# Reordering of the mixer schedule: FoX query/key norms interleaved with the RWKV inverse levels, last projections moved later

A Trainium2 kernel in raw Bass, reviewed for correctness before it was run.

## The reference

~~~python
import jax, jax.numpy as jnp
from jax import lax
import numpy as np
D_MODEL = 1024
BATCH = 1
SEQ = 256
DEPTH = 1
PLE_DIM = 256
HEAD_DIM = 64
FOX_HEADS = 8
RWKV_HEADS = 8
FOX_WIDTH = FOX_HEADS * HEAD_DIM
RWKV_WIDTH = RWKV_HEADS * HEAD_DIM
MIX_WIDTH = FOX_WIDTH + RWKV_WIDTH
Q_BLOCK = 128
DECAY_LORA = 64
ICLR_LORA = 64
GATE_LORA = 128
FOX_IN = 4 * FOX_WIDTH + FOX_HEADS
RWKV_IN = 3 * RWKV_WIDTH + DECAY_LORA + ICLR_LORA + GATE_LORA
IN_WIDTH = FOX_IN + RWKV_IN
FOX_SPLIT_IDX = (FOX_WIDTH, 2 * FOX_WIDTH, 3 * FOX_WIDTH, 4 * FOX_WIDTH)
RWKV_SPLIT_IDX = (RWKV_WIDTH, 2 * RWKV_WIDTH, 3 * RWKV_WIDTH,
                  3 * RWKV_WIDTH + DECAY_LORA, 3 * RWKV_WIDTH + DECAY_LORA + ICLR_LORA)
N_EXPERTS = 32
TOP_K = 4
EXPERT_FF = 1024
SWIGLU_LIMIT = 7.0
SWIGLU_ALPHA = 1.702
MOE_BLOCK = 256
NORM_EPS = 1e-6
GN_EPS = 64e-5
kernel_name = "fox_rwkv7_hybrid_moe_ple_block"
def rmsnorm(x, g):
    xf = x.astype(jnp.float32)
    y = xf * lax.rsqrt(jnp.mean(xf * xf, axis=-1, keepdims=True) + NORM_EPS)
    return (y * g.astype(jnp.float32)).astype(x.dtype)
def token_shift(z):
    return jnp.pad(z[:, :-1], ((0, 0), (1, 0), (0, 0)))
def fox_attention(q, k, v, log_f):
    B, S, H, Dh = q.shape
    nblk = S // Q_BLOCK
    c = jnp.cumsum(log_f, axis=1)
    c_keys = c.transpose(0, 2, 1)
    qb = q.reshape(B, nblk, Q_BLOCK, H, Dh).transpose(1, 0, 2, 3, 4)
    cb = c.reshape(B, nblk, Q_BLOCK, H).transpose(1, 0, 3, 2)
    kpos = jnp.arange(S)
    scale = HEAD_DIM ** -0.5
    def block(args):
        i, q_i, c_i = args
        s = jnp.einsum('bqhd,bkhd->bhqk', q_i, k, preferred_element_type=jnp.float32) * scale
        s = s + (c_i[..., :, None] - c_keys[..., None, :])
        qpos = i * Q_BLOCK + jnp.arange(Q_BLOCK)
        s = jnp.where(kpos[None, :] <= qpos[:, None], s, -jnp.inf)
        pr = jax.nn.softmax(s, axis=-1)
        return jnp.einsum('bhqk,bkhd->bqhd', pr.astype(v.dtype), v)
    out = lax.map(block, (jnp.arange(nblk), qb, cb))
    return out.transpose(1, 0, 2, 3, 4).reshape(B, S, H, Dh)
def rwkv7_recurrence(r, w, k, v, a, b):
    B, S, H, N = r.shape
    def step(state, inp):
        r_t, w_t, k_t, v_t, a_t, b_t = inp
        sa = jnp.einsum('bhvk,bhk->bhv', state, a_t)
        state = (state * w_t[:, :, None, :] + sa[..., None] * b_t[:, :, None, :]
                 + v_t[..., None] * k_t[:, :, None, :])
        return state, jnp.einsum('bhvk,bhk->bhv', state, r_t)
    xs = tuple(t.transpose(1, 0, 2, 3) for t in (r, w, k, v, a, b))
    _, y = lax.scan(step, jnp.zeros((B, H, N, N), jnp.float32), xs)
    return y.transpose(1, 0, 2, 3)
def rwkv7_time_mix(z_all, mu, w0, w2, a0, a2, g2, k_k, k_a, r_k, ln_w, ln_b):
    B, S, _ = z_all.shape
    f32 = jnp.float32
    z = (z_all + (token_shift(z_all) - z_all) * mu).astype(f32)
    r, k, v, zw, za, zg = jnp.split(z, RWKV_SPLIT_IDX, axis=-1)
    w_log = -jax.nn.softplus(-(w0.astype(f32) + jnp.tanh(zw) @ w2.astype(f32))) - 0.5
    decay = jnp.exp(-jnp.exp(w_log))
    a = jax.nn.sigmoid(a0.astype(f32) + za @ a2.astype(f32))
    g = jax.nn.sigmoid(zg) @ g2.astype(f32)
    heads = lambda t: t.reshape(B, S, RWKV_HEADS, HEAD_DIM)
    kk = heads(k * k_k.astype(f32))
    kk = kk / jnp.maximum(jnp.sqrt(jnp.sum(kk * kk, axis=-1, keepdims=True)), 1e-12)
    k = k * (1.0 + (a - 1.0) * k_a.astype(f32))
    rh, kh, vh, ah = heads(r), heads(k), heads(v), heads(a)
    y = rwkv7_recurrence(rh, heads(decay), kh, vh, -kk, kk * ah)
    mean = jnp.mean(y, axis=-1, keepdims=True)
    var = jnp.mean(jnp.square(y - mean), axis=-1, keepdims=True)
    y = ((y - mean) * lax.rsqrt(var + GN_EPS)).reshape(B, S, RWKV_WIDTH)
    y = y * ln_w.astype(f32) + ln_b.astype(f32)
    bonus = jnp.sum(rh * kh * r_k.astype(f32), axis=-1, keepdims=True) * vh
    y = (y + bonus.reshape(B, S, RWKV_WIDTH)) * g
    return y.astype(z_all.dtype)
def moe_ffn(h, w_router, b_router, w_gu, b_gu, w_down, b_down):
    B, S, D = h.shape
    xt = h.reshape(-1, D)
    N = xt.shape[0]
    NK = N * TOP_K
    logits = (xt @ w_router).astype(jnp.float32) + b_router.astype(jnp.float32)
    top_val, top_idx = lax.top_k(logits, TOP_K)
    gates = jax.nn.softmax(top_val, axis=-1)
    flat_e = top_idx.reshape(-1)
    flat_tok = jnp.arange(NK) // TOP_K
    order = jnp.argsort(flat_e)
    e_sorted, tok_sorted, g_sorted = flat_e[order], flat_tok[order], gates.reshape(-1)[order]
    counts = jnp.bincount(flat_e, length=N_EXPERTS)
    group_start = jnp.cumsum(counts) - counts
    padded = ((counts + MOE_BLOCK - 1) // MOE_BLOCK) * MOE_BLOCK
    pad_end = jnp.cumsum(padded)
    pad_start = pad_end - padded
    dest = pad_start[e_sorted] + (jnp.arange(NK) - group_start[e_sorted])
    n_blocks = -(-NK // MOE_BLOCK) + N_EXPERTS
    P = n_blocks * MOE_BLOCK
    pad_tok = jnp.full((P,), N, jnp.int32).at[dest].set(tok_sorted.astype(jnp.int32))
    pad_gate = jnp.zeros((P,), jnp.float32).at[dest].set(g_sorted)
    block_e = jnp.clip(jnp.searchsorted(pad_end, jnp.arange(n_blocks) * MOE_BLOCK, side='right'),
                       0, N_EXPERTS - 1)
    def expert_block(args):
        idx, gt, e = args
        xb = jnp.take(xt, idx, axis=0, mode='fill', fill_value=0)
        hh = (xb @ w_gu[e] + b_gu[e]).astype(jnp.float32)
        glu = jnp.minimum(hh[:, :EXPERT_FF], SWIGLU_LIMIT)
        lin = jnp.clip(hh[:, EXPERT_FF:], -SWIGLU_LIMIT, SWIGLU_LIMIT)
        act = (glu * jax.nn.sigmoid(SWIGLU_ALPHA * glu) * (lin + 1.0)).astype(xt.dtype)
        return (act @ w_down[e] + b_down[e]).astype(jnp.float32) * gt[:, None]
    y_pad = lax.map(expert_block, (pad_tok.reshape(n_blocks, MOE_BLOCK),
                                   pad_gate.reshape(n_blocks, MOE_BLOCK), block_e))
    out = jnp.zeros((N, D), jnp.float32).at[pad_tok].add(y_pad.reshape(P, D), mode='drop')
    return out.astype(h.dtype).reshape(B, S, D)
def setup_inputs(seed: int = 0) -> dict:
    key = jax.random.key(seed)
    ks = iter(jax.random.split(key, 40))
    L = DEPTH
    f32 = jnp.float32
    def nrm(shape, scale):
        return jax.random.normal(next(ks), shape, f32) * scale
    def gain(shape):
        return 1.0 + nrm(shape, 0.05)
    def unif(shape, lo, hi):
        return jax.random.uniform(next(ks), shape, f32, minval=lo, maxval=hi)
    return {
        "x": nrm((BATCH, SEQ, D_MODEL), 1.0),
        "p": nrm((DEPTH, BATCH, SEQ, PLE_DIM), 1.0),
        "mix_norm": gain((L, D_MODEL)),
        "w_in": nrm((L, D_MODEL, IN_WIDTH), D_MODEL ** -0.5),
        "fox_f_bias": unif((L, FOX_HEADS), 1.0, 5.0),
        "fox_q_norm": gain((L, HEAD_DIM)),
        "fox_k_norm": gain((L, HEAD_DIM)),
        "rwkv_mu": unif((L, RWKV_IN), 0.0, 1.0),
        "rwkv_w0": unif((L, RWKV_WIDTH), -6.5, -1.5),
        "rwkv_w2": nrm((L, DECAY_LORA, RWKV_WIDTH), 0.1),
        "rwkv_a0": nrm((L, RWKV_WIDTH), 0.1),
        "rwkv_a2": nrm((L, ICLR_LORA, RWKV_WIDTH), 0.1),
        "rwkv_g2": nrm((L, GATE_LORA, RWKV_WIDTH), GATE_LORA ** -0.5),
        "rwkv_k_k": 0.85 + nrm((L, RWKV_WIDTH), 0.02),
        "rwkv_k_a": 1.0 + nrm((L, RWKV_WIDTH), 0.02),
        "rwkv_r_k": nrm((L, RWKV_HEADS, HEAD_DIM), 0.1),
        "rwkv_ln_w": gain((L, RWKV_WIDTH)),
        "rwkv_ln_b": nrm((L, RWKV_WIDTH), 0.01),
        "w_out": nrm((L, MIX_WIDTH, D_MODEL), MIX_WIDTH ** -0.5),
        "moe_norm": gain((L, D_MODEL)),
        "w_router": nrm((L, D_MODEL, N_EXPERTS), D_MODEL ** -0.5),
        "b_router": nrm((L, N_EXPERTS), 0.01),
        "w_gu": nrm((L, N_EXPERTS, D_MODEL, 2 * EXPERT_FF), D_MODEL ** -0.5),
        "b_gu": nrm((L, N_EXPERTS, 2 * EXPERT_FF), 0.01),
        "w_down": nrm((L, N_EXPERTS, EXPERT_FF, D_MODEL), EXPERT_FF ** -0.5),
        "b_down": nrm((L, N_EXPERTS, D_MODEL), 0.01),
        "ple_norm": gain((L, D_MODEL)),
        "w_ple_gate": nrm((L, D_MODEL, D_MODEL), D_MODEL ** -0.5),
        "w_ple_proj": nrm((L, PLE_DIM, D_MODEL), PLE_DIM ** -0.5),
        "final_norm": gain((D_MODEL,)),
    }
def reference(x, p, mix_norm, w_in, fox_f_bias, fox_q_norm, fox_k_norm, rwkv_mu, rwkv_w0, rwkv_w2,
              rwkv_a0, rwkv_a2, rwkv_g2, rwkv_k_k, rwkv_k_a, rwkv_r_k, rwkv_ln_w, rwkv_ln_b, w_out,
              moe_norm, w_router, b_router, w_gu, b_gu, w_down, b_down, ple_norm, w_ple_gate,
              w_ple_proj, final_norm):
    B, S, _ = x.shape
    for i in range(DEPTH):
        h = rmsnorm(x, mix_norm[i])
        z = h @ w_in[i]
        z_fox, z_rwkv = z[..., :FOX_IN], z[..., FOX_IN:]
        fq, fk, fv, fog, ff = jnp.split(z_fox, FOX_SPLIT_IDX, axis=-1)
        hd = lambda t: t.reshape(B, S, FOX_HEADS, HEAD_DIM)
        q = rmsnorm(hd(fq), fox_q_norm[i])
        k = rmsnorm(hd(fk), fox_k_norm[i])
        log_f = jax.nn.log_sigmoid(ff.astype(jnp.float32) + fox_f_bias[i].astype(jnp.float32))
        fox_out = fox_attention(q, k, hd(fv), log_f).reshape(B, S, FOX_WIDTH) * jax.nn.sigmoid(fog)
        rwkv_out = rwkv7_time_mix(z_rwkv, rwkv_mu[i], rwkv_w0[i], rwkv_w2[i], rwkv_a0[i], rwkv_a2[i],
                                  rwkv_g2[i], rwkv_k_k[i], rwkv_k_a[i], rwkv_r_k[i],
                                  rwkv_ln_w[i], rwkv_ln_b[i])
        x = x + jnp.concatenate([fox_out, rwkv_out], axis=-1) @ w_out[i]
        x = x + moe_ffn(rmsnorm(x, moe_norm[i]), w_router[i], b_router[i], w_gu[i], b_gu[i],
                        w_down[i], b_down[i])
        gate = jax.nn.sigmoid(rmsnorm(x, ple_norm[i]) @ w_ple_gate[i])
        x = x + gate * (p[i] @ w_ple_proj[i])
    return rmsnorm(x, final_norm)
_drawn_inputs = setup_inputs
def setup_inputs(seed=0):
    import zlib
    import numpy as np
    out = dict(_drawn_inputs(seed))
    spreads = {}
    factors = {'fox_q_norm': 3.666,
     'fox_k_norm': 3.784,
     'rwkv_k_k': 2.892,
     'rwkv_ln_b': 4.426,
     'b_gu': 8.0,
     'b_down': 8.0,
     'ple_norm': 6.95}
    for name, (base, spread) in spreads.items():
        noise = np.random.default_rng([zlib.crc32(name.encode()), seed]).standard_normal(out[name].shape)
        drawn = base * np.exp(spread * noise) if base else spread * noise
        out[name] = __import__('jax').numpy.asarray(drawn.astype(out[name].dtype))
    for name, factor in factors.items():
        out[name] = (out[name] * factor).astype(out[name].dtype)
    return out
~~~

## The kernel before

This version passed the check below.

Parts that the change does not touch are left out, as marked.

~~~python
from contextlib import ExitStack
import concourse.bass as bass
from concourse import mybir
F32 = mybir.dt.float32
F16 = mybir.dt.float16
I32 = mybir.dt.int32
ALU = mybir.AluOpType
ACT = mybir.ActivationFunctionType
AX = mybir.AxisListType
P = 128
D = 1024
SEQ = 256
TB = SEQ // P
KD = D // P
PLE = 256
HD = 64
NHEAD = 8
NJ = NHEAD * HD // P
CH = 64
NC = SEQ // CH
NE = 32
TOPK = 4
FF = 1024
KF = FF // P
LIMIT = 7.0
SALPHA = 1.702
EPS = 1e-6
GN_EPS = 64e-5
DECAY = 0.6065306597126334
SLOTS = 64
NCH = SEQ // SLOTS
NITEM = NE + SEQ * TOPK // SLOTS
IW = NITEM + 1
NSLOT = 6
NRAW = 3
WSCALE = 64.0
MARKS = 3
PW = 512
FAR = 1000.0
FOXW, RW0 = NHEAD * HD, 4 * NHEAD * HD + NHEAD
ZP = [(RW0 + 3 * FOXW, 256), (RW0 + FOXW, PW), (RW0, PW), (RW0 + 2 * FOXW, PW),
      (0, PW), (FOXW, PW), (3 * FOXW, PW), (2 * FOXW, PW)]
NPRE = len(ZP) + 2
Z_PIECE = [0] * 2 + [1] * 4 + [2] * 4 + [3] * 4 + [4] * 4 + [5] * 4 + [6] * 4
NZ = len(Z_PIECE)
N_SHIFT = 14
Z_DONE = [2, 6, 10, 14, 18, 22, 26, NZ + 3]
def layout(spec):
    at, out = 0, {}
    for name, n in spec:
        out[name] = (at, at + n)
        at += n
    return out, at
CONST, NCONST = layout([("ident", P), ("blk", P), ("inclT", CH), ("strictT", CH), ("m0", CH)]
                       + [(f"m{k}T", CH) for k in range(6)]
                       + [("eye", CH), ("causal", 3 * P), ("reset", SEQ), ("tri", P), ("ones", SEQ),
                          ("iota_s", 2 * SLOTS), ("delta", NHEAD), ("iota_i", IW), ("thr", 1), ("eval", 1),
                          ("far", P)])
PARAM, NPARAM = layout([("mix", KD), ("moe", KD), ("ple", KD), ("mu", N_SHIFT), ("w0", NJ), ("a0", NJ), ("k_k", NJ),
                        ("k_a", NJ), ("r_k", NJ), ("ln_w", NJ), ("ln_b", NJ), ("qn", 1), ("kn", 1), ("fb", 1)])
LEVELS = range(1, 6)
_heads = iter([("sc", 0), ("sc", 1)]
              + [x for h in range(NHEAD) for x in [("pt", h), ("o", h)] + [("sc", h + 2)] * (h + 2 < NHEAD)])
def take(n):
    return [x for _, x in zip(range(n), _heads)]
MIX_ORDER = [("vp", 0), ("z", 18), ("bp", 0), ("z", 19), ("kp", 0), ("z", 20), ("ma", 0), ("z", 21), ("mk", 0),
             ("z", 22), ("aa", 0), ("z", 23), ("zh", 24), ("q", 1), ("z", 24), ("t", 1), ("tt", 1),
             ("zh", 25), ("q", 2), ("z", 25), ("t", 2), ("tt", 2), ("zh", 26), ("q", 3), ("z", 26), ("t", 3), ("tt", 3),
             ("zh", 27), ("q", 4), ("z", 27), ("t", 4), ("tt", 4), ("zh", 28), ("q", 5), ("z", 28), ("tt", 5),
             ("qss", 0), ("x", 0), ("u", 0), ("kss", 0), ("d", 0), ("y", 0)]
for _c in range(1, NC):
    MIX_ORDER += take(1) + [("x", _c)] + take(1) + [("u", _c)] + take(2) + [("d", _c)] + take(1 + _c % 2)
    MIX_ORDER += [("y", _c)] + take(2)
MIX_ORDER += take(99)
PE_STEPS = ([f"hT{k}" for k in range(KD)] + ["z0", "z1"] + [f"z{n}" for n in range(2, 6)] + ["uwua"]
            + [f"z{n}" for n in range(6, 10)] + ["g", "ssk"] + [f"z{n}" for n in range(10, 18)] + ["bn"])
PE_STEPS += [f"{kind}{n}" for kind, n in MIX_ORDER if kind != "zh"]
PE_STEPS += ["mean", "var", "xo0", "xo1", "xo2", "xo3"] + [f"h2T{k}" for k in range(KD)]
PE_STEPS += ["logits", "rank", "rrT", "grT", "count", "pos", "ri", "gi", "ei"]
ON_VECTOR = {"ma": ["at"], "mk": ["mk"], "aa": ["aa", "mq1"], "z": [], "vp": [], "bp": [], "kp": [],
             "qss": ["qn", "ksqf"], "kss": ["kn", "ck0", "ck1"], "x": [], "y": []}
ON_SCALAR = {"vp": ["vp"], "bp": ["bp"], "kp": ["kp"], "qss": ["qrs"], "kss": ["krs"]}
mixv, mixa = [], []
for kind, n in MIX_ORDER:
    mixv += ON_VECTOR.get(kind, [])
    mixa += ON_SCALAR.get(kind, [])
    if kind == "z":
        mixa += [f"z{n}"]
        mixv += ["ffabs"] * (n == NZ) + ["fc", "qsq"] * (n == NZ + 2)
        mixa += ["ffe", "ffl"] * (n == NZ)
    elif kind == "q":
        mixv += [f"mq{n + 1}"] * (n < 5)
        mixa += [f"q{n}"]
    elif kind in ("t", "tt"):
        mixv += [f"{kind}{n}"]
    elif kind == "sc":
        mixv += [f"mx{n}"] + [f"ck{n + 2}"] * (n + 2 < NHEAD)
        mixa += [f"p{n}"]
    elif kind == "pt":
        mixv += [f"pr{n}"]
        mixa += [f"pt{n}"]
    elif kind == "o":
        mixv += [f"o{n}"] * (n % 2)
    elif kind == "u":
        mixv += [f"u{n}"]
    elif kind == "d":
        mixv += [f"s{n}"]
    elif kind in ("x", "y"):
        mixa += [f"{kind}{n}"]
DVE_STEPS = (["init", "rstd0", "hn0", "rstd1", "hn1"] + [f"hT{k}" for k in range(0, KD, 2)]
             + [f"sh{n}" for n in range(6)] + ["ksq", "scan"] + [f"sh{n}" for n in range(6, 10)] + ["kmax", "kk", "bprod"]
             + [f"sh{n}" for n in range(10, 14)] + ["tildes"]
             + mixv + ["cent", "vsq", "mix"] + [f"xo{g}" for g in range(4)]
             + [f"h2T{k}" for k in range(0, KD, 2)] + ["rs2", "h2"]
             + ["lg", "sel", "gr", "rr", "rrT", "valid", "oh", "tabs"])
ACT_STEPS = (["ssq0", "sd0", "ssq1", "sd1"] + [f"hT{k}" for k in range(1, KD, 2)]
             + [f"z{n}" for n in range(6)] + ["lz", "swaa"] + [f"z{n}" for n in range(6, 10)] + ["nk", "exps", "g"]
             + [f"z{n}" for n in range(10, 18)] + mixa
             + ["gsd"] + [f"h2T{k}" for k in range(1, KD, 2)] + ["ssq2", "sd2", "hh", "lex", "grT"])
def fox_rwkv7_moe_ple(nc, t, out):
    with ExitStack() as ctx:
        def sb(name, shape, dt=F32):
            return ctx.enter_context(nc.sbuf_tensor(name, shape, dt))
        def sem(name):
            return ctx.enter_context(nc.semaphore(name))
        PS = ctx.enter_context(nc.psum_tensor("PS", [P, 8, 512], F32))
        PSF = PS[:, :, :].rearrange("p b n -> p (b n)")
        ring = sb("ring", [P, NSLOT, KD * PW])
        con = sb("con", [P, NCONST])
        prm = sb("prm", [P, NPARAM])
        xq = sb("xq", [P, TB * D])
        hT = sb("hT", [P, KD, SEQ])
        B = sb("B", [P, 15, D])
        FG = sb("FG", [P, NJ, SEQ])
        FV = sb("FV", [P, TB, FOXW])
        rz = sb("rz", [P, 4, SEQ + 4])
        LZ = sb("LZ", [P, 2, SEQ])
# ... lines 138 to 141 left out
        S = sb("S", [P, 2, NJ * HD])
        XU = sb("XU", [P, 2, NJ * HD])
        WC = sb("WC", [P, NJ * NC])
        col = sb("col", [P, 32])
        epsc = sb("epsc", [P, 4])
        EI = sb("EI", [1, 64], I32)
        RI = sb("RI", [P, IW, TB])
        GI = sb("GI", [P, IW, TB])
# ... lines 150 to 164 left out
        def two(b):
            return PSF[:, b * 512:b * 512 + 1024]
        xs = xq[:, :].rearrange("p (b d) -> p b d", b=TB)
        QT = xq[:, 0:D].rearrange("p (j t) -> p j t", j=NJ)
        KT = xq[:, D:2 * D].rearrange("p (j t) -> p j t", j=NJ)
        hn = B[:, 0:2, :]
        AR = B[:, 10:12, :].rearrange("p a n -> p (a n)").rearrange("p (g s c) -> p g s c", g=16, s=2)
        rzf = rz[:, :, :].rearrange("p a b -> p (a b)")[:, 0:1024]
        att = rz[:, :, :].rearrange("p a b -> p (a b)")[:, 0:768].rearrange("p (s n) -> p s n", s=2)
        lzf = LZ[:, :, :].rearrange("p a b -> p (a b)")[:, 0:384]
# ... lines 175 to 189 left out
        HH = half(B[:, 12, :]).rearrange("p (b d) -> p b d", b=TB)
        HL = half(B[:, 13, :]).rearrange("p (b d) -> p b d", b=TB)
        xh, xl, ah, al = (half(fv2[:, a:a + 256]) for a in (0, 256, 512, 768))
        PM = half(rzf[:, 0:TB * SLOTS // 2]).rearrange("p (b t) -> p b t", b=TB)
        PG = rzf[:, 128:128 + 2 * TB * SLOTS].rearrange("p (b t) -> p b t", b=TB)
        GTs = rzf[:, 512:768]
        ysb = B[:, 11, 0:512]
        zpad = B[:, 11, 512:1024]
        CQ, CK, CKh = lora[:, 0:SEQ], lora[:, SEQ:2 * SEQ], lora[:, 2 * SEQ:3 * SEQ]
        tmp8 = rzf[0:8, 0:768].rearrange("p (s t) -> p s t", s=3)
        R = fv2[:, 0:24 * NE].rearrange("p (s e) -> p s e", e=NE)
        RRT, GRT = lora[:, 0:SEQ], lora[:, SEQ:2 * SEQ]
        SEL4 = lora[:, 2 * SEQ:3 * SEQ].rearrange("p (b n) -> p b n", b=TB)
        OH = lora[:, 768:768 + IW]
        TOP = lora[:, 832:848].rearrange("p (b n) -> p b n", b=TB)
        GTEQ = LZ[:, 0, 0:192]
# ... lines 206 to 216 left out
        s_dve = sem("vector_steps_done")
        s_act = sem("scalar_steps_done")
        s_vl = sem("vector_op_done")
        s_al = sem("scalar_op_done")
# ... lines 221 to 240 left out
        pe_at = value(PE_STEPS)
        dve_at, act_at = value(DVE_STEPS), value(ACT_STEPS)
        TPE_STEPS = ["t0", "t1", "pp"] + [f"gate{g}" for g in range(4)]
        TDVE_STEPS = ["x30", "x31", "hT0", "hT1", "rstd"]
        TACT_STEPS = ["hT0", "ssq0", "hT1", "ssq1", "sd"]
# ... lines 246 to 248 left out
        tpe_at, tdve_at, tact_at = value(TPE_STEPS), value(TDVE_STEPS), value(TACT_STEPS)
        tables = {"dve": (DVE_STEPS, s_dve), "act": (ACT_STEPS, s_act), "pe": (PE_STEPS, s_pe),
                  "tdve": (TDVE_STEPS, s_tdve), "tact": (TACT_STEPS, s_tact), "tpe": (TPE_STEPS, s_tpe)}
        done = dict.fromkeys(tables, 0)
# ... lines 253 to 259 left out
        def _(sp):
# ... lines 261 to 273 left out
            for n, slot, before in ((6, 0, 1), (7, 1, 5), (8, 4, 17), (9, 5, 21)):
                sp.wait_ge(s_pe, pe_at[f"z{before}"])
                src = t[f"wz{n}"] if n < len(ZP) else t["wo"][n - len(ZP)]
                sp.dma_start(ring[:, slot, :], src).then_inc(s_slot[slot], 16)
            for q, before in ((0, 25), (1, NZ + 2), (2, 9)):
                sp.wait_ge(s_pe, pe_at[f"z{before}"])
                sp.dma_start(ring[:, q, :], t["we"][0, q]).then_inc(s_slot[q], 16)
            sp.wait_ge(s_pe, pe_at[f"sc{NHEAD - 1}"])
            sp.dma_start(xq[:, :], t["x"]).then_inc(s_x2, 16)
            sp.wait_ge(s_dve, dve_at[f"o{NHEAD - 1}"])
            sp.dma_start(bT.rearrange("p e n -> p (e n)"), t["bT"]).then_inc(s_bt, 16)
# ... lines 285 to 303 left out
            last_item = sp.value_load(EI[0:1, NITEM + 1:NITEM + 2], min_val=NE - 1, max_val=NITEM - 1)
            with sp.Fori(0, last_item) as i:
                e = sp.value_load(EI[0:1, bass.ds(i + 1, 1)], min_val=0, max_val=NE - 1)
                for q in range(6):
                    sp.wait_ge(s_lo, 6 * i + (q + 4))
                    sp.dma_start(ring[:, q % NRAW, :], t["we"][bass.ds(e, 1), q, :, :].rearrange("a p n -> (a p) n"))\
                        .then_inc(s_slot[q % NRAW], 16)
            for g in range(4):
                b, q = g // 2, g % 2
                cols = slice(q * PW, (q + 1) * PW)
                sp.wait_ge(s_tdve, tdve_at[f"out{g}"])
                sp.dma_start(out[:, b, cols], xs[:, b, cols]).then_inc(s_out, 16)
            sp.wait_ge(s_out, 16 * 4)
        @block.tensor
        def _(pe):
            def fin(mm, name):
                finish(mm, "pe", name)
            ident = c_("ident")
            blk = c_("blk")
            pe.wait_ge(s_in, 32)
            for b in range(TB):
                pe.wait_ge(s_dve, dve_at[f"hn{b}"])
                for k in range(KD):
                    mm = pe.transpose(PS[:, k, b * P:(b + 1) * P], hn[:, b, k * P:(k + 1) * P], ident)
                    if b == TB - 1:
                        fin(mm, f"hT{k}")
            pe.wait_ge(s_act, act_at[f"hT{KD - 1}"])
            pe.wait_ge(s_dve, dve_at[f"hT{KD - 2}"])
            def z(n, halves=(0, 1)):
                if n >= 4 and 0 in halves:
                    pe.wait_ge(s_act, act_at[f"z{n - 4}"])
                piece = Z_PIECE[n] if n < NZ else 7
                first = n >= NZ or n == 0 or Z_PIECE[n - 1] != piece
                if first and n != NZ:
                    pe.wait_ge(s_slot[piece % NSLOT], 16 * (piece // NSLOT + 1))
                if n == NZ:
                    pe.wait_ge(s_aux, 64)
                width = ZP[piece][1]
                w = ring[:, piece % NSLOT, 0:KD * width].rearrange("p (k c) -> p k c", k=KD)
                at = (n - Z_PIECE.index(piece)) * P if n < NZ else 0
                for k in range(4 * halves[0], 4 * halves[-1] + 4):
                    flags = dict(start=(k == 0), stop=(k == KD - 1))
                    if n < NZ:
                        mm = pe.matmul(bank(n % 4, SEQ), w[:, k, at:at + P], hT[:, k, :], **flags)
                    elif n == NZ:
                        mm = pe.matmul(PS[0:NHEAD, n % 4, 0:SEQ], wff[:, k, :], hT[:, k, :], **flags)
                    else:
                        b = n - NZ - 1
                        mm = pe.matmul(bank(n % 4), hT[:, k, b * P:(b + 1) * P], w[:, k, :], **flags)
                if 1 in halves:
                    fin(mm, f"z{n}")
            def sums(b0, src, name):
                for j in range(NJ):
                    mm = pe.matmul(PS[:, b0 + j // 2, (j % 2) * SEQ:(j % 2 + 1) * SEQ], blk, src[:, j, :],
                                   start=True, stop=True)
                fin(mm, name)
            for n in range(6):
                z(n)
            pe.wait_ge(s_act, act_at["lz"])
            pe.wait_ge(s_aux, 64)
            for j in range(NJ):
                cols = slice((j % 2) * SEQ, (j % 2 + 1) * SEQ)
                pe.matmul(PS[:, 4 + j // 2, cols], lora[0:64, j * P:(j + 1) * P], LZ[0:64, 0, :], start=True, stop=True)
# ... lines 367 to 369 left out
            for n in range(6, 10):
                z(n)
            pe.wait_ge(s_act, act_at["swaa"])
            for j in range(NJ):
                mm = pe.matmul(PS[:, 4 + j // 2, (j % 2) * SEQ:(j % 2 + 1) * SEQ],
# ... lines 375 to 380 left out
            pe.wait_ge(s_dve, dve_at["bprod"])
            pe.wait_ge(s_act, act_at["nk"])
            sums(6, b4(7), "bn")
            def per_head(b0, lhs, rhs, n=CH):
                for g in range(16):
                    for h2 in range(2):
                        rows = slice(64 * h2, 64 * h2 + 64)
                        f = PSF[rows, b0 * 512 + g * n:b0 * 512 + (g + 1) * n]
                        mm = pe.matmul(f, lhs(rows, g), rhs(rows, g), start=True, stop=True)
                return mm
            def eye(rows, g):
                return con[rows, CONST["ident"][0] + rows.start:CONST["ident"][0] + rows.stop]
            def blocks(i):
                return lambda rows, g: b16(i)[rows, g, :]
            pe.wait_ge(s_dve, dve_at["tildes"])
            pe.wait_ge(s_act, act_at["g"])
            def ar(rows, g):
                return AR[rows, g, :, :].rearrange("p s c -> p (s c)")
            def matrices(kind):
                if kind == "vp":
                    fin(per_head(4, blocks(2), eye), "vp0")
                elif kind == "bp":
                    fin(per_head(6, blocks(4), eye), "bp0")
                elif kind == "kp":
                    pe.wait_ge(s_act, act_at["vp"])
                    fin(per_head(4, blocks(1), eye), "kp0")
                elif kind == "ma":
                    pe.wait_ge(s_act, act_at["kp"])
                    fin(per_head(4, blocks(4), ar, 2 * CH), "ma0")
                elif kind == "mk":
                    pe.wait_ge(s_dve, dve_at["at"])
                    fin(per_head(4, blocks(1), ar, 2 * CH), "mk0")
                elif kind == "aa":
                    pe.wait_ge(s_dve, dve_at["mk"])
                    fin(per_head(4, lambda rows, g: AR[rows, g, 0, :], blocks(4)), "aa0")
                elif kind == "qss":
                    pe.wait_ge(s_dve, dve_at["qsq"])
                    pe.wait_ge(s_act, act_at[f"z{NZ + 2}"])
                    sums(0, rzf.rearrange("p (j t) -> p j t", j=NJ), "qss0")
                elif kind == "kss":
                    pe.wait_ge(s_dve, dve_at["ksqf"])
                    sums(2, rzf.rearrange("p (j t) -> p j t", j=NJ), "kss0")
            def level(kind, k):
                if kind == "q":
                    pe.wait_ge(s_dve, dve_at[f"tt{k - 1}" if k > 1 else "mq1"])
                    fin(per_head(4, blocks(1), blocks(8)), f"q{k}")
                elif kind == "t":
                    pe.wait_ge(s_act, act_at[f"q{k}"])
                    fin(per_head(6, blocks(14), blocks(4)), f"t{k}")
                else:
                    pe.wait_ge(s_act, act_at[f"q{k}"])
                    fin(per_head(4, blocks(4), blocks(14)), f"tt{k}")
            def head(kind, h):
                j, rows = h // 2, slice(64 * (h % 2), 64 * (h % 2) + 64)
                dec = slice(rows.start, rows.start + 40)
                if kind == "sc":
                    pe.wait_ge(s_dve, dve_at[f"ck{h}"])
                    for b in range(TB):
                        o = PS[:, h % 2, b * P:(2 * b + 1) * P]
                        n = (b + 1) * P
                        pe.matmul(o, QT[rows, j, b * P:(b + 1) * P], KT[rows, j, 0:n], start=True, stop=False)
                        mm = pe.matmul(o, CQ[dec, b * P:(b + 1) * P], CKh[dec, 0:n], start=False, stop=True)
                elif kind == "pt":
                    pe.wait_ge(s_dve, dve_at[f"pr{h}"])
                    for i in range(3):
                        mm = pe.transpose(PS[:, 2, i * P:(i + 1) * P], att[:, h % 2, i * P:(i + 1) * P], ident)
                else:
                    pe.wait_ge(s_act, act_at[f"pt{h}"])
                    if h % 2 == 0 and h >= 2:
                        pe.wait_ge(s_dve, dve_at[f"o{h - 1}"])
                    v = slice(h * HD, (h + 1) * HD)
# ... lines 452 to 455 left out
            def state(kind, c):
# ... lines 457 to 477 left out
                elif kind == "u":
                    pe.wait_ge(s_act, act_at[f"x{c}"])
                    mm = both(5, [(blk_(14), of(XU, 0))])
                elif kind == "d":
                    pe.wait_ge(s_dve, dve_at[f"u{c}"])
                    mm = both(7, [(blk_(6), of(XU, 1)), (blk_(7), blk_(3))])
                else:
                    if c:
                        pe.wait_ge(s_act, act_at[f"y{c - 1}"])
                    mm = both(6, [(of(S, c % 2), ar_(1)), (of(XU, 1), blk_(12)), (blk_(3), blk_(13))])
                fin(mm, f"{kind}{c}")
            for kind, n in MIX_ORDER:
                if kind == "zh":
                    z(n, halves=(0,))
                elif kind == "z":
                    z(n, halves=(1,) if ("zh", n) in MIX_ORDER else (0, 1))
                elif kind in ("q", "t", "tt"):
                    level(kind, n)
# ... lines 496 to 501 left out
            def w_out(g, first):
# ... lines 503 to 507 left out
                return mm
            pe.wait_ge(s_act, act_at[f"y{NC - 1}"])
            sums(4, b4(8), "mean")
            pe.wait_ge(s_dve, dve_at[f"o{NHEAD - 1}"])
# ... lines 512 to 523 left out
            for k in range(KD):
                if k >= 4:
                    if k % 2:
                        pe.wait_ge(s_act, act_at[f"h2T{k - 4}"])
                    else:
                        pe.wait_ge(s_dve, dve_at[f"h2T{k - 4}"])
                for b in range(TB):
                    mm = pe.transpose(PS[:, 4 + k % 4, b * P:(b + 1) * P], xs[:, b, k * P:(k + 1) * P], ident)
                fin(mm, f"h2T{k}")
            pe.wait_ge(s_act, act_at[f"h2T{KD - 1}"])
            pe.wait_ge(s_dve, dve_at[f"h2T{KD - 2}"])
            for b in range(TB):
# ... lines 536 to 557 left out
            pe.wait_ge(s_dve, dve_at["oh"])
            pe.wait_ge(s_act, act_at["grT"])
            for b in range(TB):
                mm = pe.matmul(PS[:, 6, b * 64:b * 64 + IW], RRT[:, b * P:(b + 1) * P], OH, start=True, stop=True)
# ... lines 562 to 668 left out
        def _(pool):
            pool.wait_ge(s_act, act_at["hh"])
            pool.tensor_tensor(HL, H2, HH, ALU.subtract).then_inc(s_hl, 1)
        @block.scalar
        def _(act):
# ... lines 674 to 676 left out
                ins.then_inc(s_al, 1)
                act.wait_ge(s_al, chain[0])
            def fin(ins, name):
                finish(ins, "act", name)
            def pe_done(name):
                act.wait_ge(s_pe, pe_at[name])
            eps = epsc[:, 0:1]
            act.wait_ge(s_dve, dve_at["init"])
            for b in range(TB):
                act.wait_ge(s_x[b], 16)
                fin(act.activation(hT[:, 4 * b:4 * b + 4, :].rearrange("p a b -> p (a b)"), xs[:, b, :], ACT.Square,
                                   accum_out=col[:, b:b + 1]), f"ssq{b}")
                act.wait_ge(s_act, act_at[f"ssq{b}"])
                fin(act.activation(col[:, 2 + b:3 + b], col[:, b:b + 1], ACT.Sqrt, bias=eps, scale=1.0 / D), f"sd{b}")
            act.wait_ge(s_in, 32)
            for k in range(1, KD, 2):
                pe_done(f"hT{k}")
                fin(act.activation(hT[:, k, :], bank(k, SEQ), ACT.Copy, scale=p_("mix", k)), f"hT{k}")
            def z(n):
                pe_done(f"z{n}")
                if n < N_SHIFT:
                    if n >= 4:
                        act.wait_ge(s_dve, dve_at[f"sh{n - 4}"])
                    fin(act.activation(rz[:, n % 4, 1:SEQ + 1], bank(n % 4, SEQ), ACT.Copy), f"z{n}")
                elif n < 18:
                    fin(act.activation(QT[:, n - 14, :], bank(n % 4, SEQ), ACT.Copy), f"z{n}")
                elif n < 22:
                    fin(act.activation(KT[:, n - 18, :], bank(n % 4, SEQ), ACT.Copy), f"z{n}")
                elif n < NZ:
                    fin(act.activation(FG[:, n - 22, :], bank(n % 4, SEQ), ACT.Sigmoid), f"z{n}")
                elif n == NZ:
                    fin(act.activation(tmp8[:, 0, :], PS[0:NHEAD, n % 4, 0:SEQ], ACT.Identity,
                                       bias=p_("fb")[0:NHEAD, :]), f"z{n}")
                else:
                    fin(act.activation(FV[:, n - NZ - 1, :], bank(n % 4), ACT.Copy), f"z{n}")
            for n in range(6):
                z(n)
            act.wait_ge(s_dve, dve_at["sh1"])
            act.activation(LZ[0:64, 0, :], LZ[0:64, 0, :], ACT.Tanh)
            fin(act.activation(LZ[:, 1, :], LZ[:, 1, :], ACT.Sigmoid), "lz")
            pe_done("uwua")
            for j in range(NJ):
                cols = slice((j % 2) * SEQ, (j % 2 + 1) * SEQ)
                act.activation(b4(3)[:, j, :], PS[:, 4 + j // 2, cols], ACT.Sigmoid, bias=p_("w0", j))
                ins = act.activation(b4(4)[:, j, :], PS[:, 6 + j // 2, cols], ACT.Sigmoid, bias=p_("a0", j))
            fin(ins, "swaa")
            for n in range(6, 10):
                z(n)
            act.wait_ge(s_dve, dve_at["kmax"])
            link(act.activation(B[:, 7, :], B[:, 7, :], ACT.Ln, scale=2.0 ** 30))
            fin(act.activation(B[:, 7, :], B[:, 7, :], ACT.Exp, scale=-0.5, bias=epsc[:, 2:3]), "nk")
            act.wait_ge(s_dve, dve_at["scan"])
            act.activation(B[:, 3, :], B[:, 3, :], ACT.Exp, scale=-DECAY)
            act.activation(B[:, 9, :], B[:, 8, :], ACT.Exp, scale=-DECAY)
            fin(act.activation(B[:, 8, :], B[:, 8, :], ACT.Exp, scale=DECAY), "exps")
            pe_done("g")
            fin(act.activation(B[:, 5, :], two(4), ACT.Copy), "g")
            for n in range(10, 18):
                z(n)
            def rsqrt(dst, src, eps_col):
                link(act.activation(dst, src, ACT.Ln, bias=eps_col, scale=1.0 / HD))
                return act.activation(dst, dst, ACT.Exp, scale=-0.5)
            for kind, n in MIX_ORDER:
                if kind == "z":
                    z(n)
                    if n == NZ:
                        act.wait_ge(s_dve, dve_at["ffabs"])
                        fin(act.activation(tmp8[:, 1, :], tmp8[:, 1, :], ACT.Exp, scale=-1.0), "ffe")
                        act.wait_ge(s_act, act_at["ffe"])
                        fin(act.activation(tmp8[:, 1, :], tmp8[:, 1, :], ACT.Ln, bias=1.0), "ffl")
                elif kind in ("vp", "bp", "kp"):
                    i, b0 = {"vp": (3, 4), "bp": (6, 6), "kp": (7, 4)}[kind]
                    pe_done(f"{kind}0")
                    fin(act.activation(B[:, i, :], two(b0), ACT.Copy), kind)
                elif kind == "qss":
                    pe_done("qss0")
                    fin(rsqrt(rzf, two(0), eps), "qrs")
                elif kind == "kss":
                    pe_done("kss0")
                    fin(rsqrt(rzf, two(2), eps), "krs")
                elif kind == "q":
                    pe_done(f"q{n}")
# ... lines 759 to 793 left out
            fin(ins, "ssq2")
            act.wait_ge(s_act, act_at["ssq2"])
            fin(act.activation(col[:, 2:4], col[:, 0:2], ACT.Sqrt, bias=eps, scale=1.0 / D), "sd2")
            high(0, 2)
# ... lines 798 to 859 left out
        def _(v):
# ... lines 861 to 868 left out
            def pe_done(name):
                v.wait_ge(s_pe, pe_at[name])
            def act_done(name):
                v.wait_ge(s_act, act_at[name])
            def tt(o, a, b, op):
                return v.tensor_tensor(o, a, b, op)
# ... lines 875 to 881 left out
            for b in range(TB):
                act_done(f"sd{b}")
                fin(v.reciprocal(col[:, 4 + b:5 + b], col[:, 2 + b:3 + b]), f"rstd{b}")
                v.wait_ge(s_x[b], 16)
# ... lines 886 to 890 left out
            def shift(n):
                dst = LZ[:, n, :] if n < 2 else b4((1, 0, 2)[(n - 2) // 4])[:, (n - 2) % 4, :]
                act_done(f"z{n}")
                link(tt(dst, rz[:, n % 4, 0:SEQ], rz[:, n % 4, 1:SEQ + 1], ALU.subtract))
                fin(v.scalar_tensor_tensor(out=dst, in0=dst, scalar=p_("mu", n), in1=rz[:, n % 4, 1:SEQ + 1],
# ... lines 896 to 901 left out
            fin(tt(B[:, 7, :], B[:, 6, :], B[:, 6, :], ALU.mult), "ksq")
            act_done("swaa")
            for j in range(NJ):
                ins = v.tensor_tensor_scan(b4(8)[:, j, :], c_("reset"), b4(3)[:, j, :], 0.0, ALU.mult, ALU.add)
# ... lines 906 to 910 left out
            fin(v.tensor_scalar(B[:, 7, :], two(6), 1e-24, None, ALU.max), "kmax")
            act_done("nk")
            fin(tt(B[:, 6, :], B[:, 6, :], B[:, 7, :], ALU.mult), "kk")
            for j in range(NJ):
# ... lines 915 to 922 left out
            for n in range(10, 14):
                shift(n)
            act_done("exps")
            tt(AR[:, :, 1, :], b16(0), b16(9), ALU.mult)
            v.scalar_tensor_tensor(out=AR[:, :, 0, :], in0=b16(6), scalar=-1.0, in1=b16(3),
                                   op0=ALU.mult, op1=ALU.mult)
            v.tensor_copy(WC[:, :].unsqueeze(2), b16(9)[:, :, CH - 1:CH])
            tt(B[:, 1, :], B[:, 1, :], B[:, 8, :], ALU.mult)
            link(tt(B[:, 4, :], B[:, 4, :], B[:, 6, :], ALU.mult))
            link(tt(B[:, 4, :], B[:, 4, :], B[:, 8, :], ALU.mult))
            pe_done("bn")
            fin(tt(B[:, 0, :], two(6), B[:, 2, :], ALU.mult), "tildes")
            def blocks4():
                return PSF[:, 2048:4096].rearrange("p (g s c) -> p g s c", g=16, s=2)
            def normalise(off, name, scale, step):
                link(tt(xq[:, off:off + D], xq[:, off:off + D], rzf, ALU.mult))
                fin(v.tensor_scalar(xq[:, off:off + D], xq[:, off:off + D], p_(name), scale, ALU.mult, ALU.mult), step)
            def mask_level(k):
                if k > 1:
                    pe_done(f"q{k - 1}")
                fin(tt(b16(1), b16(9), bc(f"m{k}T"), ALU.mult), f"mq{k}")
            def decay_rows(h):
                if h >= 2:
                    pe_done(f"sc{h - 2}")
                a = CONST["delta"][0] + h
                dec = slice(64 * (h % 2), 64 * (h % 2) + 40)
                fin(v.tensor_scalar(CKh[dec, :], CK[dec, :], con[dec, a:a + 1], None, ALU.mult), f"ck{h}")
            for kind, n in MIX_ORDER:
                if kind == "z" and n == NZ:
                    link(v.memset(lora[:, 0:2 * SEQ], 0.0))
                    for a in (0, 64):
                        v.memset(CQ[a + 32:a + 40, :], 1.0)
                        v.memset(CK[a:a + 8, :], 1.0)
                    act_done(f"z{NZ}")
                    link(v.tensor_scalar(tmp8[:, 1, :], tmp8[:, 0, :], -1.0, None, ALU.mult))
                    link(tt(tmp8[:, 1, :], tmp8[:, 0, :], tmp8[:, 1, :], ALU.max))
                    fin(v.tensor_scalar(tmp8[:, 2, :], tmp8[:, 0, :], 0.0, None, ALU.min), "ffabs")
                elif kind == "z" and n == NZ + 2:
                    act_done("ffl")
                    link(tt(tmp8[:, 0, :], tmp8[:, 2, :], tmp8[:, 1, :], ALU.subtract))
                    link(v.tensor_tensor_scan(CQ[0:8, :], c_("ones")[0:8, :], tmp8[:, 0, :], 0.0, ALU.mult, ALU.add))
                    v.tensor_copy(CQ[64:72, :], CQ[0:8, :])
                    v.tensor_scalar(CK[96:104, :], CQ[0:8, :], -1.0, None, ALU.mult)
                    fin(v.tensor_scalar(CK[32:40, :], CQ[0:8, :], -1.0, None, ALU.mult), "fc")
                    fin(tt(rzf, xq[:, 0:D], xq[:, 0:D], ALU.mult), "qsq")
                elif kind == "qss":
                    act_done("qrs")
                    normalise(0, "qn", HD ** -0.5, "qn")
                    fin(tt(rzf, xq[:, D:2 * D], xq[:, D:2 * D], ALU.mult), "ksqf")
                elif kind == "kss":
                    act_done("krs")
                    normalise(D, "kn", 1.0, "kn")
                    decay_rows(0)
                    decay_rows(1)
                elif kind == "ma":
                    pe_done("ma0")
                    tt(b16(9), blocks4()[:, :, 0, :], bc("strictT"), ALU.mult)
                    fin(tt(b16(12), blocks4()[:, :, 1, :], bc("inclT"), ALU.mult), "at")
                elif kind == "mk":
                    pe_done("mk0")
                    tt(b16(2), blocks4()[:, :, 0, :], bc("strictT"), ALU.mult)
                    fin(tt(b16(13), blocks4()[:, :, 1, :], bc("inclT"), ALU.mult), "mk")
                elif kind == "aa":
                    pe_done("aa0")
                    tt(b16(8), banks16(4), bc("m0"), ALU.mult)
                    link(tt(b16(14), b16(9), bc("m0T"), ALU.mult))
                    tt(b16(8), b16(8), bc("eye"), ALU.add)
                    fin(tt(b16(14), b16(14), bc("eye"), ALU.add), "aa")
                    mask_level(1)
                elif kind == "q" and n < 5:
                    mask_level(n + 1)
                elif kind == "t":
                    pe_done(f"t{n}")
                    fin(tt(B[:, 8, :], two(6), B[:, 8, :], ALU.add), f"t{n}")
                elif kind == "tt":
                    pe_done(f"tt{n}")
                    fin(tt(B[:, 14, :], two(4), B[:, 14, :], ALU.add), f"tt{n}")
                elif kind == "sc":
                    pe_done(f"sc{n}")
                    if n >= 2:
                        pe_done(f"pt{n - 2}")
                    a, m = att[:, n % 2, :], 22 + 2 * (n % 2)
                    link(tt(a, PS[:, n % 2, 0:3 * P], c_("causal"), ALU.add))
                    v.tensor_reduce(col[:, m:m + 1], a[:, 0:P], AX.X, ALU.max)
                    link(v.tensor_reduce(col[:, m + 1:m + 2], a[:, P:3 * P], AX.X, ALU.max))
                    fin(v.tensor_scalar(col[:, m:m + 2], col[:, m:m + 2], -1.0, None, ALU.mult), f"mx{n}")
                    if n + 2 < NHEAD:
                        decay_rows(n + 2)
                elif kind == "pt":
                    act_done(f"p{n}")
                    a, u = att[:, n % 2, :], 26 + 2 * (n % 2)
                    link(v.reciprocal(col[:, u:u + 2], col[:, u:u + 2]))
                    v.tensor_scalar(a[:, 0:P], a[:, 0:P], col[:, u:u + 1], None, ALU.mult)
                    fin(v.tensor_scalar(a[:, P:3 * P], a[:, P:3 * P], col[:, u + 1:u + 2], None, ALU.mult), f"pr{n}")
                elif kind == "o" and n % 2:
                    pe_done(f"o{n}")
                    j = n // 2
# ... lines 1020 to 1034 left out
            fin(tt(B[:, 1, :], B[:, 8, :], B[:, 8, :], ALU.mult), "vsq")
            act_done("gsd")
            link(tt(B[:, 8, :], B[:, 8, :], B[:, 1, :], ALU.mult))
            for j in range(NJ):
# ... lines 1039 to 1058 left out
            low(0, 1)
            act_done("sd2")
            fin(v.reciprocal(col[:, 4:6], col[:, 2:4]), "rs2")
            v.wait_ge(s_gm, 16)
# ... lines 1063 to 1090 left out
            SEL = R[:, 2:4, :]
            fin(tt(SEL, cum, gt, ALU.add), "sel")
            act_done("lex")
            EX = R[:, 20:22, :]
            link(tt(EX, EX, SEL, ALU.mult))
# ... lines 1096 to 1106 left out
            RT = R[:, 22:24, :]
# ... lines 1108 to 1142 left out
            LINKS = 6
# ... lines 1144 to 1253 left out
def kernel(**inputs):
# ... lines 1255 to 1266 left out
    R_, K_, V_, L_ = mu[0:512], mu[512:1024], mu[1024:1536], mu[1536:1792]
    prm = np.zeros((P, NPARAM), np.float32)
    for name, w in [("mix", cols(a["mix_norm"][0])), ("moe", cols(a["moe_norm"][0])), ("ple", cols(a["ple_norm"][0])),
# ... lines 1270 to 1273 left out
                    ("qn", np.tile(a["fox_q_norm"][0], 2)[:, None]), ("kn", np.tile(a["fox_k_norm"][0], 2)[:, None])]:
# ... lines 1275 to 1293 left out
    for name, w in host.items():
        w = np.ascontiguousarray(w)
        arrays[f"in_{name}"] = w
        t[name] = nc.dram_tensor(f"in_{name}", w.shape, mybir.dt.from_np(w.dtype), kind="ExternalInput").ap()
    out = nc.dram_tensor("out_0", (SEQ, D), F32, kind="ExternalOutput").ap()
# ... lines 1299 to 1302 left out
~~~

## The change

The change moves the FoX query and key norm sums ("qss", "kss") up between the RWKV triangular-inverse levels, and spreads projections z25 to z28 over the later levels and the first state step. The tensor engine then has independent work while each level waits on the vector and scalar engines. The forget-gate prefix sums and the first two decay rows are built after z27, and the first attention score is issued before y0. New waits on "qrs", "krs" and "kn" protect the PSUM banks and the `rz` scratch that the norms now share with the late projections.

~~~diff
--- before.py
+++ after.py
@@ -64,11 +64,12 @@
 def take(n):
     return [x for _, x in zip(range(n), _heads)]
 MIX_ORDER = [("vp", 0), ("z", 18), ("bp", 0), ("z", 19), ("kp", 0), ("z", 20), ("ma", 0), ("z", 21), ("mk", 0),
              ("z", 22), ("aa", 0), ("z", 23), ("zh", 24), ("q", 1), ("z", 24), ("t", 1), ("tt", 1),
-             ("zh", 25), ("q", 2), ("z", 25), ("t", 2), ("tt", 2), ("zh", 26), ("q", 3), ("z", 26), ("t", 3), ("tt", 3),
-             ("zh", 27), ("q", 4), ("z", 27), ("t", 4), ("tt", 4), ("zh", 28), ("q", 5), ("z", 28), ("tt", 5),
-             ("qss", 0), ("x", 0), ("u", 0), ("kss", 0), ("d", 0), ("y", 0)]
+             ("qss", 0), ("q", 2), ("t", 2), ("tt", 2), ("kss", 0), ("q", 3), ("zh", 25), ("t", 3), ("tt", 3),
+             ("z", 25), ("q", 4), ("zh", 26), ("t", 4), ("tt", 4), ("z", 26), ("q", 5), ("zh", 27), ("tt", 5),
+             ("z", 27), ("x", 0), ("zh", 28), ("u", 0), ("z", 28), ("d", 0)]
+MIX_ORDER += take(1) + [("y", 0)]
 for _c in range(1, NC):
     MIX_ORDER += take(1) + [("x", _c)] + take(1) + [("u", _c)] + take(2) + [("d", _c)] + take(1 + _c % 2)
     MIX_ORDER += [("y", _c)] + take(2)
 MIX_ORDER += take(99)
@@ -77,17 +78,17 @@
 PE_STEPS += [f"{kind}{n}" for kind, n in MIX_ORDER if kind != "zh"]
 PE_STEPS += ["mean", "var", "xo0", "xo1", "xo2", "xo3"] + [f"h2T{k}" for k in range(KD)]
 PE_STEPS += ["logits", "rank", "rrT", "grT", "count", "pos", "ri", "gi", "ei"]
 ON_VECTOR = {"ma": ["at"], "mk": ["mk"], "aa": ["aa", "mq1"], "z": [], "vp": [], "bp": [], "kp": [],
-             "qss": ["qn", "ksqf"], "kss": ["kn", "ck0", "ck1"], "x": [], "y": []}
+             "qss": ["qn", "ksqf"], "kss": ["kn"], "x": [], "y": []}
 ON_SCALAR = {"vp": ["vp"], "bp": ["bp"], "kp": ["kp"], "qss": ["qrs"], "kss": ["krs"]}
 mixv, mixa = [], []
 for kind, n in MIX_ORDER:
     mixv += ON_VECTOR.get(kind, [])
     mixa += ON_SCALAR.get(kind, [])
     if kind == "z":
         mixa += [f"z{n}"]
-        mixv += ["ffabs"] * (n == NZ) + ["fc", "qsq"] * (n == NZ + 2)
+        mixv += ["qsq"] * (n == NZ - 3) + ["ffabs"] * (n == NZ) + ["fc", "ck0", "ck1"] * (n == NZ + 1)
         mixa += ["ffe", "ffl"] * (n == NZ)
     elif kind == "q":
         mixv += [f"mq{n + 1}"] * (n < 5)
         mixa += [f"q{n}"]
@@ -331,8 +332,12 @@
             pe.wait_ge(s_dve, dve_at[f"hT{KD - 2}"])
             def z(n, halves=(0, 1)):
                 if n >= 4 and 0 in halves:
                     pe.wait_ge(s_act, act_at[f"z{n - 4}"])
+                    if n == NZ - 1:
+                        pe.wait_ge(s_act, act_at["qrs"])
+                    elif n == NZ:
+                        pe.wait_ge(s_act, act_at["krs"])
                 piece = Z_PIECE[n] if n < NZ else 7
                 first = n >= NZ or n == 0 or Z_PIECE[n - 1] != piece
                 if first and n != NZ:
                     pe.wait_ge(s_slot[piece % NSLOT], 16 * (piece // NSLOT + 1))
@@ -414,9 +419,9 @@
                     pe.wait_ge(s_dve, dve_at["mk"])
                     fin(per_head(4, lambda rows, g: AR[rows, g, 0, :], blocks(4)), "aa0")
                 elif kind == "qss":
                     pe.wait_ge(s_dve, dve_at["qsq"])
-                    pe.wait_ge(s_act, act_at[f"z{NZ + 2}"])
+                    pe.wait_ge(s_act, act_at[f"z{NZ - 2}"])
                     sums(0, rzf.rearrange("p (j t) -> p j t", j=NJ), "qss0")
                 elif kind == "kss":
                     pe.wait_ge(s_dve, dve_at["ksqf"])
                     sums(2, rzf.rearrange("p (j t) -> p j t", j=NJ), "kss0")
@@ -704,8 +709,9 @@
                     fin(act.activation(KT[:, n - 18, :], bank(n % 4, SEQ), ACT.Copy), f"z{n}")
                 elif n < NZ:
                     fin(act.activation(FG[:, n - 22, :], bank(n % 4, SEQ), ACT.Sigmoid), f"z{n}")
                 elif n == NZ:
+                    act.wait_ge(s_dve, dve_at["kn"])
                     fin(act.activation(tmp8[:, 0, :], PS[0:NHEAD, n % 4, 0:SEQ], ACT.Identity,
                                        bias=p_("fb")[0:NHEAD, :]), f"z{n}")
                 else:
                     fin(act.activation(FV[:, n - NZ - 1, :], bank(n % 4), ACT.Copy), f"z{n}")
@@ -956,25 +962,27 @@
                     act_done(f"z{NZ}")
                     link(v.tensor_scalar(tmp8[:, 1, :], tmp8[:, 0, :], -1.0, None, ALU.mult))
                     link(tt(tmp8[:, 1, :], tmp8[:, 0, :], tmp8[:, 1, :], ALU.max))
                     fin(v.tensor_scalar(tmp8[:, 2, :], tmp8[:, 0, :], 0.0, None, ALU.min), "ffabs")
-                elif kind == "z" and n == NZ + 2:
+                elif kind == "z" and n == NZ - 3:
+                    act_done(f"z{n}")
+                    fin(tt(rzf, xq[:, 0:D], xq[:, 0:D], ALU.mult), "qsq")
+                elif kind == "z" and n == NZ + 1:
                     act_done("ffl")
                     link(tt(tmp8[:, 0, :], tmp8[:, 2, :], tmp8[:, 1, :], ALU.subtract))
                     link(v.tensor_tensor_scan(CQ[0:8, :], c_("ones")[0:8, :], tmp8[:, 0, :], 0.0, ALU.mult, ALU.add))
                     v.tensor_copy(CQ[64:72, :], CQ[0:8, :])
                     v.tensor_scalar(CK[96:104, :], CQ[0:8, :], -1.0, None, ALU.mult)
                     fin(v.tensor_scalar(CK[32:40, :], CQ[0:8, :], -1.0, None, ALU.mult), "fc")
-                    fin(tt(rzf, xq[:, 0:D], xq[:, 0:D], ALU.mult), "qsq")
+                    decay_rows(0)
+                    decay_rows(1)
                 elif kind == "qss":
                     act_done("qrs")
                     normalise(0, "qn", HD ** -0.5, "qn")
                     fin(tt(rzf, xq[:, D:2 * D], xq[:, D:2 * D], ALU.mult), "ksqf")
                 elif kind == "kss":
                     act_done("krs")
                     normalise(D, "kn", 1.0, "kn")
-                    decay_rows(0)
-                    decay_rows(1)
                 elif kind == "ma":
                     pe_done("ma0")
                     tt(b16(9), blocks4()[:, :, 0, :], bc("strictT"), ALU.mult)
                     fin(tt(b16(12), blocks4()[:, :, 1, :], bc("inclT"), ALU.mult), "at")
~~~

## The check

The check is the build for the chip, then a run in the instruction-level simulator with its race detector on. The run must end, and the outputs must be finite and agree with the reference within bounds. The ways it can end:

A. it passes
B. a data race: two accesses to the same memory (SBUF, PSUM or DRAM) that nothing orders, a PSUM bank conflict among them
C. a semaphore race: a wait that different increments can meet, or an increment or clear that is not ordered with a wait and can change what the wait sees
D. deadlock or hang: instructions wait on each other for ever, whether the build finds the cycle, the simulator stops, or the run times out
E. NaN or inf turns up in an output or on the way
F. wrong values: finite, but they differ from the reference by more than the check allows
G. a read of memory that was never written or still holds another tile's data, or an access out of bounds
H. the build refuses the kernel: no space, an operand or instruction that the hardware rules do not allow, or a check of the builder such as low-precision accumulation
I. the chip stops the program with an error

## The review, before the run

With NZ = 26, z(n) uses bank n % 4: z24→0, z25→1, z26→2, z27→3, z28→0. "qss" uses banks 0–1 and "kss" uses banks 2–3. Inverse levels stay in banks 4–7.

**Norm banks: safe.**
- qss0 waits for ACT z24, which also covers z21 in bank 1.
- kss0 follows that wait, and z22 and z23 precede z24 on ACT.
- zh25 waits for "qrs" and zh26 for "krs".
- zh27 (bank 3) and zh28 (bank 0) come later in PE order, so those waits cover them.

**`rz` scratch: safe.** The chain is qsq → PE qss0 → ACT qrs → DVE qn and ksqf → PE kss0 → krs → kn. ACT writes `tmp8` at z26 only after `act.wait_ge(s_dve, dve_at["kn"])`. `att` is written after the scan has read `tmp8`.

**Step tables: safe.**
- qsq at z23, ffabs at z26, and "fc", "ck0", "ck1" at z27 match emission order.
- There are 24 head steps: 1 + 8 + 7 + 8 = 24 are taken, so the closing `take(99)` is empty.

**Ring slots: safe.** Slot 0 is reloaded after z25 and slot 1 after z28, by step name.

**Deadlock: none found.** PE kss0 precedes q3. ACT krs sits between q2 and q3. DVE kn sits before mq4. ACT z26 sits after q4. Every wait points backwards.

**Bank 0, z28 against sc0: open.** The old qss waited for `act_at[f"z{NZ + 2}"]`, so ACT had emptied every projection bank before any score. That wait is now z24.
- The new tail is x0, zh28, u0, z28, d0, sc0, y0.
- z28 writes bank 0, and ACT reads it with `act.activation(FV[:, n - NZ - 1, :], bank(n % 4), ACT.Copy)`.
- sc0 then writes `PS[:, h % 2, ...]`, which is bank 0 again, on all partitions.
- Its only wait is `dve_at["ck0"]`. On the vector engine, ck0 depends on ffl, which is older than z28 on ACT.
- Between z28 and sc0, PE waits only for DVE u0 (at d0), and u0 needs ACT x0, which also precedes z28.
- No visible edge runs from ACT z28 to PE sc0. The only unseen link is the vector body of "u", which has no reason to wait for z28.

This is a write over an unfinished read, and possibly a bank collision. The Trainium skill's PSUM page says such accesses are not arbitrated and need a semaphore guard.

**`CK` on the vector engine: open, and earlier in time.** `fin(v.tensor_scalar(CK[32:40, :], ...), "fc")` is now followed directly by `decay_rows(0)`.
- `decay_rows(0)` reads `CK[0:40]`. `decay_rows(1)` reads `CK[64:104]`, which includes the freshly written `CK[96:104]`.
- For h < 2 `decay_rows` waits for nothing.
- `fin` only appears to increment: the scalar code adds an explicit `act.wait_ge(s_act, act_at["ffe"])` after such a step.
- Most other visible dependent vector pairs are closed by `link` or a round trip through another engine.
- Before the change, the round trips through "qrs" and "krs" stood between fc and ck0.

The VectorE skill page states that the pipeline drain does not make a same-engine read-after-write safe. The missing piece is a `link`, or a wait for "fc".

**Other score banks: safe.** sc1 (bank 1) follows ACT z25 through the q4 wait at t4. pt0 (bank 2) comes after ACT z26. o0 waits for ACT pt0, which follows z27 and z28, so `FV` is complete.

**Numerics.** The arithmetic is unchanged. Stale `CK` or an overwritten bank would give wrong values, but the race detector should report the missing order first.

Least trust: the two orders the old position of the norms used to supply, fc → ck0/ck1 and ACT z28 → sc0.

Chances: A 7%, B 84%, C 1%, D 3%, E 1%, F 2%, G 1%, H 1%, I 0%.
Forecast: B.

## The result

The version failed with a data race.

~~~text
PsumBankConflict: PSUM bank conflict (core 0): PE WRITE(PS) and the earlier Activation READ(PS) both use PSUM bank 0, partitions 0-31, and nothing orders them: the earlier instruction is Activation instruction #68 and engine PE is only synchronized with Activation instructions through #67. Two engines may not access one 2048-byte PSUM bank within the same 32-partition quadrant at the same time, reads included and whether or not their bytes overlap (here partitions 0-127 on Activation and 0-127 on PE): the bank is one single-ported RAM per partition and the hardware does not arbitrate. On trn2 the NEFF runs to completion and NRT reports TRAINIUM_NC_ERROR_TYPE_PSUM_COLLISION (NRT_EXEC_COMPLETED_WITH_ERR, code 1004), a colliding read can return corrupted data and a colliding Activation or DVE write is mostly dropped; measured for every pairing of a PE write, an Activation read or write and a DVE read or write in one block, clean across quadrants and across banks. Order the two with a semaphore wait, or put them on different banks. (neuron-cc's scheduler fences such pairs, in a pass concourse does not run; Tile serializes the accesses to each PSUM bank.)
Prior Instruction I-2908 : ACT Activation wait:S[tensor_steps_done]>=65 out=[dt.float32@FV_set+512:[[1024, 128], [1, 512]]] in=[dt.float32@PS_set:[[4096, 128], [1, 512]], 0, 1, 0] func=ActivationFunctionType.Copy  update:S[scalar_steps_done]++1
Current Instruction I-1229 :  PE Matmult wait:S[vector_steps_done]>=53 out=[dt.float32@PS_set:[[4096, 128], [1, 128]]] in=[dt.float32@xq_set+1024:[[2048, 64], [1, 128]], dt.float32@xq_set:[[2048, 64], [1, 128]]] start_tensor_calc=True stop_tensor_calc=False tile_size=(64, 128) tile_position=(0, 0) 
~~~

## The repair

A later version passed the same check. Against the failing version:

~~~diff
--- before.py
+++ after.py
@@ -434,18 +434,20 @@
                     fin(per_head(6, blocks(14), blocks(4)), f"t{k}")
                 else:
                     pe.wait_ge(s_act, act_at[f"q{k}"])
                     fin(per_head(4, blocks(4), blocks(14)), f"tt{k}")
             def head(kind, h):
                 j, rows = h // 2, slice(64 * (h % 2), 64 * (h % 2) + 64)
                 dec = slice(rows.start, rows.start + 40)
                 if kind == "sc":
                     pe.wait_ge(s_dve, dve_at[f"ck{h}"])
+                    if h == 0:
+                        pe.wait_ge(s_act, act_at[f"z{NZ + 2}"])
                     for b in range(TB):
                         o = PS[:, h % 2, b * P:(2 * b + 1) * P]
                         n = (b + 1) * P
                         pe.matmul(o, QT[rows, j, b * P:(b + 1) * P], KT[rows, j, 0:n], start=True, stop=False)
                         mm = pe.matmul(o, CQ[dec, b * P:(b + 1) * P], CKh[dec, 0:n], start=False, stop=True)
                 elif kind == "pt":
                     pe.wait_ge(s_dve, dve_at[f"pr{h}"])
                     for i in range(3):
                         mm = pe.transpose(PS[:, 2, i * P:(i + 1) * P], att[:, h % 2, i * P:(i + 1) * P], ident)
~~~

## Why

**The fault.** z28 is `n == NZ + 2`, with NZ = 26. Its matmuls write `bank(n % 4)`, which is bank 0. The scalar engine empties that bank with `act.activation(FV[:, n - NZ - 1, :], bank(n % 4), ACT.Copy)`. The head score `sc0` writes bank 0 again through `o = PS[:, h % 2, b * P:(2 * b + 1) * P]`.

Before the change, several edges put ACT z28 ahead of `sc0`, these two among them.
- PE waited at "qss" with `pe.wait_ge(s_act, act_at[f"z{NZ + 2}"])`, and the scores came later in PE order.
- "ck0" was emitted in the "kss" branch after `act_done("krs")`, and ACT does "krs" after z28.

The change weakens the first wait to `act_at[f"z{NZ - 2}"]`. It also moves `decay_rows(0)` to z27, where the preceding scalar wait is `act_done("ffl")`. Both edges are lost. At the same time z28 moves to just before d0, and `MIX_ORDER += take(1) + [("y", 0)]` brings `sc0` to just after d0. ACT x0 used to come after z28 and now comes before it, so PE's wait for x0 at u0 no longer covers z28 either.

**The message.** Counting the step lists, taking each step's value as its place from 1:
- The prior instruction waits for tensor step 65, which is z28. It writes the second half of `FV`, so it is ACT z28.
- The current instruction waits for vector step 53, which is "ck0". It uses 64 rows of `KT` and `QT` at tile position (0, 0) and writes 128 columns. It is the first matmul of `sc0`.
- ACT does x0 as step 54 and z28 as step 55. Counting ACT instructions, with one for each q step and for x0 (their code is left out), x0 is #67 and z28 is #68.

PE's last scalar wait is `pe.wait_ge(s_act, act_at[f"x{c}"])` at u0, hence "only synchronized with Activation instructions through #67". After it PE runs u0, z28, d0 and `sc0`. The waits at d0 and `sc0` are on u0 and "ck0" of the vector engine, and neither carries ACT z28. `sc0` can therefore start while ACT still reads bank 0, and can overwrite columns 0 to 383 of z28 before they are copied.

**The repair.** It adds only `if h == 0:` and `pe.wait_ge(s_act, act_at[f"z{NZ + 2}"])` in `head`. PE now waits for scalar step 55, which is counted when the copy completes. This cures the fault, since the read is over before the bank is written.

No cycle arises. The z28 step on ACT itself waits only for PE z28, which PE issues before `sc0`, and the repaired version ran to its end. One wait suffices for all heads, because PE runs its steps in order. The repair holds no unrelated lines.

**Not settled.** "fc" writes `CK[32:40, :]` and `decay_rows(0)` reads it next with no visible `link`. The repaired version keeps these lines and passed, so the check finds no race there. Whether the vector engine's left-out `fin` waits, or the check treats the pair as ordered for another reason, is not shown. How far the copy and `sc0` would overlap in time is not shown either.

## On a chip

It can do harm on a chip: the Trainium skill's page "PSUM — Partial Sum Buffer" says a matmul write and a ScalarE read on one bank and quadrant are not arbitrated, raise `PSUM_COLLISION` with status 1004, and can give the reader wrong data. By the code, an early `sc0` would also overwrite z28 values not yet copied into `FV`. Whether the two really overlap in time on a chip is not run.

## The review in hindsight

The review chose the right letter and named the exact pair. The deciding step was to ask what the old `act_at[f"z{NZ + 2}"]` wait had covered besides the norm sums. It then walked PE's remaining waits after z28 and concluded "No visible edge runs from ACT z28 to PE sc0." The message and the repair both confirm this.

It gave equal standing to a second suspicion, "`CK` on the vector engine: open, and earlier in time". The tool did not report that pair, although `sc0` waits for "ck0", and the repaired version passed with those lines unchanged. The inference came from the scalar engine's habit of an explicit wait after `fin`, and from how most other visible dependent vector pairs are closed. The vector engine's `fin` is among the left-out lines, so the code shown could not decide it. "The missing piece is a `link`, or a wait for "fc"" was therefore firmer than the evidence allowed.

## What to carry to other kernels

When a step that waits on another engine is moved earlier and its wait is weakened to match, list everything after the old position that the old wait also ordered. For each PSUM bank that changes owner, find the wait by which the next writer learns that the last reader has finished. A writer's wait on a third engine helps only if the step waited for comes after that engine has waited, directly or through others, for the reader. With step counters, compare the highest value of the reader's counter that the writer has waited for with the reader's own step number: here 54 against 55.
